# A change to a kernel

A Trainium2 kernel in raw Bass. Each change is traced through the code before it is run; then its result is given, and at the end why.

## The inputs

From the reference program:

~~~python
D_MODEL = 1024
BATCH = 1
SEQ = 256
DEPTH = 2
GRID_W = 64
CTX_LEN = 256
N_EVEN = (DEPTH + 1) // 2
N_ODD = DEPTH // 2
HEAD_DIM = 64
ATTN_HEADS = 8
KV_HEADS = 2
GQA_GROUP = ATTN_HEADS // KV_HEADS
WINDOW = 128
ATTN_BLOCK = 128
ROPE_BASE = 10000.0
GMLP_GROUPS = 8
GMLP_DIM = 64
CHUNK = 128
Q_W = ATTN_HEADS * HEAD_DIM
KV_W = KV_HEADS * HEAD_DIM
A_W = GMLP_GROUPS * GMLP_DIM
IN_W = Q_W + 2 * KV_W + 2 * A_W
MIX_W = Q_W + A_W
POOL_WINDOWS = (2, 4, 8, 16)
POOL_GROUPS = 4
POOL_DIM = D_MODEL // POOL_GROUPS
PEER_HEADS = 8
PEER_NKEYS = 128
PEER_EXPERTS = PEER_NKEYS * PEER_NKEYS
PEER_TOPK = 16
PEER_DKEY = 256
PEER_DHALF = PEER_DKEY // 2
PEER_BLOCK = 128
N_MOD = 6
EPS = 1e-6
N_HEADS = D_MODEL // HEAD_DIM
SB_HEADS = N_HEADS // 4
DIL_HEADS = N_HEADS - SB_HEADS
DIL_PATTERNS = ((128, 1), (512, 4), (2048, 16))
DIL_GROUP_HEADS = DIL_HEADS // len(DIL_PATTERNS)
OUT_WIDTH = (SB_HEADS + DIL_GROUP_HEADS) * HEAD_DIM
BLOCK = 128
N_BUCKETS = 32
D_FF = 2816
def setup_inputs(seed=0):
    out = dict(first_inputs(seed))
    for name, value in second_inputs(seed + 1).items():
        if name != "x":
            out[name + "_2"] = value
    return out
def setup_inputs(seed=0):
    import zlib
    import numpy as np
    out = dict(_drawn_inputs(seed))
    spreads = {}
    factors = {'norm1_g': 3.052,
     'attn_sink': 64.0,
     'gmlp_b_s': 4.895,
     'pool_scale': 5.198,
     'attn_q_norm_2': 8.0,
     'attn_k_norm_2': 8.0,
     'rw_w1_2': 8.0,
     'rw_w2_2': 8.0,
     'rw_a0_2': 2.88,
     'rw_a1_2': 3.211,
     'rw_a2_2': 3.201,
     'rw_kk_2': 28.752,
     'rw_lnx_b_2': 23.297,
     'rw_lnx_g_2': 2.943}
    for name, (base, spread) in spreads.items():
        noise = np.random.default_rng([zlib.crc32(name.encode()), seed]).standard_normal(out[name].shape)
        drawn = base * np.exp(spread * noise) if base else spread * noise
        out[name] = __import__('jax').numpy.asarray(drawn.astype(out[name].dtype))
    for name, factor in factors.items():
        out[name] = (out[name] * factor).astype(out[name].dtype)
    return out
~~~

## The kernel

This version passes the check below. Parts that the changes do not touch are left out, as marked.

~~~python
import contextlib
import numpy as np
import concourse.bass as bass
from concourse import mybir
F32 = mybir.dt.float32
U32 = mybir.dt.uint32
F32R = mybir.dt.float32r
ALU = mybir.AluOpType
ACT = mybir.ActivationFunctionType
AX = mybir.AxisListType.X
P = 128
SEQ = 256
# ... lines 13 to 18 left out
HD = 64
# ... lines 20 to 30 left out
BLK = 256
# ... lines 32 to 36 left out
TRIANGLE = 3 * P
RH = 16
C = 32
CH = P // C
# ... lines 41 to 50 left out
CONST_PARTS = [("ident", P), ("pick", 8), ("after", P), ("lt", P), ("le", P), ("ends", CH), ("iota16", 16),
               ("strict", 3 * P), ("window", NT * 512), ("cos", NT * HD), ("sin", NT * HD)]
def layout_constants():
    t = np.arange(SEQ)
    pi = np.arange(P)
    same = (pi[:, None] // C) == (pi[None, :] // C)
    quarter = HD // 4
    inv = np.power(np.float32(10000.0), -np.arange(quarter, dtype=np.float32) / np.float32(quarter))
    row, col = (t // 64).astype(np.float32), (t % 64).astype(np.float32)
    ar, ac = row[:, None] * inv[None, :], col[:, None] * inv[None, :]
    cos = np.concatenate([np.cos(ar), np.cos(ar), np.cos(ac), np.cos(ac)], 1)
    sin = np.concatenate([-np.sin(ar), np.sin(ar), -np.sin(ac), np.sin(ac)], 1)
    window = np.zeros((SEQ, 512), np.float32)
    window[:, :SEQ] = np.where(np.abs(t[:, None] - t[None, :]) <= 128, 0.0, NEG)
    s = pi % C
    lt, le = s[:, None] < s[None, :C], s[:, None] <= s[None, :C]
    odd = (pi // C % 2 == 1)[:, None]
    chunk_mask = np.where(odd, np.concatenate([le, lt], 1), np.concatenate([lt, le], 1))
    def tiles(a):
        return a.reshape(NT, P, -1).transpose(1, 0, 2).reshape(P, -1)
    parts = {
        "ident": np.eye(P), "pick": pi[:, None] == 16 * np.arange(8)[None, :], "after": (pi[:, None] > pi[None, :]),
        "lt": same & (pi[:, None] < pi[None, :]), "le": same & (pi[:, None] <= pi[None, :]),
        "ends": (pi[:, None] // C) == np.arange(CH)[None, :],
        "iota16": np.broadcast_to(np.arange(16), (P, 16)),
        "strict": np.concatenate([pi[:, None] < t[None, :], pi[:, None] < pi[None, :]], 1),
        "window": tiles(window), "cos": tiles(cos), "sin": tiles(sin),
    }
    consts = np.concatenate([np.asarray(parts[n], np.float32) for n, _ in CONST_PARTS], 1)
    bands = np.zeros((len(POOL_WINDOWS), SEQ, SEQ), np.float32)
    for g, w in enumerate(POOL_WINDOWS):
        lo, hi = np.clip(t - w // 2, 0, SEQ), np.clip(t + w // 2, 0, SEQ)
        inside = (t[:, None] >= lo[None, :]) & (t[:, None] < hi[None, :])
        bands[g] = inside / (hi - lo).astype(np.float32)[None, :] - np.eye(SEQ)
    dist = np.arange(512) - (SEQ - 1)
    half = N_BUCKETS // 2
    large = half + (np.log(np.maximum(dist, 1).astype(np.float32) / half) / np.log(MAX_DISTANCE / half)
                    * (N_BUCKETS - half)).astype(np.int32)
    bucket = np.where(dist < half, dist, np.minimum(large, N_BUCKETS - 1))
    onehot = np.zeros((N_BUCKETS + 1, DIL_GROUPS, 512), np.float32)
    for g, (w, r) in enumerate(DIL_PATTERNS):
        ok = (dist >= 0) & (dist % r == 0) & (dist <= w)
        for j in range(512):
            if ok[j]:
                onehot[bucket[j], g, j] = 1.0 / SCALE
            else:
                onehot[N_BUCKETS, g, j] = 1.0
    chunks = np.concatenate([same & (pi[:, None] > pi[None, :]), chunk_mask, lt, le], 1).astype(np.float32)
    bands = bands.reshape(len(POOL_WINDOWS), NT, P, SEQ).transpose(2, 0, 1, 3).reshape(P, -1)
    return {"consts": np.ascontiguousarray(consts), "chunks": chunks, "bands": np.ascontiguousarray(bands), "onehot": onehot,
            "edge_mask": (pi[None, :] == P - 8 + pi[:, None] // TOPK).astype(np.float32)}
class Count:
    def __init__(self, nc, name):
        self.sem, self.n = nc.alloc_semaphore(name), 0
    def up(self, ins, by=1):
        ins.then_inc(self.sem, by)
        self.n += by
        return self.n
class Kit:
    def __init__(self, nc, dram):
        self.nc, self.dram, self.counts, self.taken = nc, dram, {}, 0
        self.bank = [nc.alloc_psum_tensor(f"bank{i}", [P, 512], F32) for i in range(8)]
        self.step = {e: Count(nc, f"{e}_step") for e in ("dve", "act", "pool")}
    def count(self, name):
        if name not in self.counts:
            self.counts[name] = Count(self.nc, name)
        return self.counts[name]
    def sb(self, name, shape, dt=F32):
        self.taken += 1
        return self.nc.sbuf_tensor(f"{name}_{self.taken}", shape, dt)
    def dve(self, ins):
        self.nc.vector.wait_ge(self.step["dve"].sem, self.step["dve"].up(ins))
    def pool(self, ins):
        self.nc.gpsimd.wait_ge(self.step["pool"].sem, self.step["pool"].up(ins))
    def act(self, ins):
        self.nc.scalar.wait_ge(self.step["act"].sem, self.step["act"].up(ins))
    def roots(self, act, jobs):
        ready, made = self.count("variance_ready"), self.count("root_made")
# ... lines 129 to 134 stand in the diff
    def __init__(self, kit):
        nc = kit.nc
        self.ring = nc.alloc_sbuf_tensor("weight_ring", [P, SLOTS, 2048], F32)
        self.landed = [nc.alloc_semaphore(f"block_landed{i}") for i in range(SLOTS)]
        self.multiplied = nc.alloc_semaphore("block_multiplied")
        self.blocks, self.issued, self.used = [], 0, 0
    def add(self, srcs):
        self.blocks += srcs
    def tile(self, b, kc):
        return self.ring[:, b % SLOTS, :].rearrange("p (k n) -> p k n", k=kc)
    def issue(self, sp, upto):
        for b in range(self.issued, min(upto, len(self.blocks))):
            if b >= SLOTS:
                sp.wait_ge(self.multiplied, b - SLOTS + 1)
            src = self.blocks[b]
            dst = self.tile(b, src.shape[1]) if src.shape[1] * src.shape[2] == 2048 else self.ring[:, b % SLOTS, 0:src.shape[2]].unsqueeze(1)
            sp.dma_start(dst, src).then_inc(self.landed[b % SLOTS], 16)
        self.issued = max(self.issued, min(upto, len(self.blocks)))
    def wait(self, pe, b):
        pe.wait_ge(self.landed[b % SLOTS], 16 * (b // SLOTS + 1))
def bcast(row, n):
    return row.partition_broadcast(P).rearrange("p a n -> p (a n)")
def columns(w):
    return [w[b].rearrange("p (k n) -> p k n", k=KD) for b in range(w.shape[0])]
class ModRows:
    MULTIPLIED = [(0, 2), (0, 4), (1, 1), (1, 0)]
    SUMMED = [(0, 3), (0, 5), (1, 2)]
    LATE = [(1, 3), (1, 4), (1, 5)]
    LINES = MULTIPLIED[0:2] + SUMMED[0:2] + MULTIPLIED[2:] + SUMMED[2:]
    def __init__(self, kit, dram):
        self.kit, self.dram = kit, dram
        self.vectors = self.LINES
        self.chunks = [(l, v, c) for l, v in self.MULTIPLIED for c in range(MOD_CHUNKS)]
        self.halves = len(self.SUMMED) * KD
        self.landed = [kit.count(f"mod_chunk_landed{i}") for i in range(MOD_SLOTS)]
        self.half_landed = [kit.count(n) for n in ("mod_half_landed0", "mod_half_landed1_sb_logw", "mod_half_landed2_sb_after")]
        self.late_landed = self.landed + self.half_landed + [kit.count(n) for n in (
            "columns_landed_late5", "consts_landed_late6", "x_landed_late7")]
        self.multiplied, self.added = kit.count("mod_chunk_multiplied"), kit.count("mod_line_added")
        self.accumulated, self.reduced, self.sum_added = (kit.count(n) for n in (
            "mod_half_accumulated_sb_log", "mod_sum_reduced_sb_kept", "mod_sum_added_quarter_summed"))
        self.biased, self.stored = kit.count("mod_bias_landed"), kit.count("mod_row_stored")
        self.at = {"multiply": 0, "add": 0, "fetch": 0, "accumulate": 0, "half": HALF_SLOTS}
        self.done = []
    def place(self, ring, half_ring, sums, lines, cwide):
        self.ring, self.half_ring, self.sums, self.lines, self.cwide = ring, half_ring, sums, lines, cwide
    def line(self, vector):
        return self.lines[self.LINES.index(vector)]
    def row(self, layer, v):
        return bcast(self.dram["mod_rows"][layer:layer + 1, v * D:(v + 1) * D], D)
    def stored_at(self, vector):
        assert vector in self.done
        return 16 * len(self.done)
    def partial(self, pe, bank, w, c):
        for kk in range(2):
            k = 2 * c + kk
            for j in range(4):
                mm = self.kit.nc.tensor.matmul(bank[32 * j:32 * j + 32, 0:BLK], self.cwide[:, k, :],
                                               w[:, kk, j * BLK:(j + 1) * BLK], start=(k == 0), stop=(k == KD - 1))
        return mm
    def multiply(self, pe, n):
        for b in range(self.at["multiply"], self.at["multiply"] + n):
            v, c = b // MOD_CHUNKS, b % MOD_CHUNKS
            pe.wait_ge(self.landed[b % MOD_SLOTS].sem, 16 * (b // MOD_SLOTS + 1))
            if c == 0 and v >= 1:
                pe.wait_ge(self.added.sem, v)
            self.partial(pe, self.kit.bank[6], self.ring[:, b % MOD_SLOTS, :].rearrange("p (k n) -> p k n", k=2), c) \
                .then_inc(self.multiplied.sem, 1)
        self.at["multiply"] += n
    def reduce(self, pe, i):
        pe.wait_ge(self.accumulated.sem, KD * (i + 1))
        if i:
            pe.wait_ge(self.sum_added.sem, i)
        for j in range(4):
            mm = self.kit.nc.tensor.matmul(self.kit.bank[7][32 * j:32 * j + 32, 0:BLK], self.kit.ones[:, 0:32],
                                           self.sums[:, i % 2, j * BLK:(j + 1) * BLK], start=True, stop=True)
        self.reduced.up(mm)
# ... lines 212 to 299 left out
def opening(kit, dram, rows, bias, xc, hcT, x_hi, x_lo, junk, sc, gains, first_halves):
# ... lines 301 to 313 left out
    with kit.sb("ss", [P, 3, 2 * NT]) as ss, kit.sb("first_rows", [P, 2, BLK]) as part, \
            kit.sb("columns", [P, 5 * KD]) as cols, kit.sb("c_silu", [P, 2, KD]) as cs, nc.Block() as block:
# ... lines 316 to 319 left out
        def _(sp):
            cols_in.up(sp.dma_start(cols[:], dram["columns"]), 16)
            W.issue(sp, 1)
            consts_in.up(sp.dma_start(kit.consts[:], dram["consts"]), 16)
# ... lines 324 to 370 left out
        def _(act):
            act.wait_ge(cols_in.sem, 16)
            siluced.up(nc.scalar.activation(cs[:].rearrange("p v k -> p (v k)"), cols[:, 0:2 * KD], ACT.Silu))
# ... lines 374 to 390 left out
        def _(dve):
# ... lines 392 to 420 left out
            for i in range(2):
                src = kit.bank[7][:, 0:32].rearrange("p (a i j v) -> p a i j v", a=2, i=2, j=4)[:, :, i]
                bias_col = cols[:, 2 * KD:4 * KD].rearrange("p (a j i) -> p a j i", a=2, i=2)[:, :, :, i]
# ... lines 424 to 426 left out
            ready.up(nc.vector.scalar_tensor_tensor(out=gains[:], in0=sc[:, 1], scalar=1.0,
                                                    in1=cols[:, 4 * KD:5 * KD].unsqueeze(2).to_broadcast([P, KD, 2]),
# ... lines 429 to 443 left out
def first_block(kit, dram, rows, vec, bias, shared):
# ... lines 445 to 451 left out
    with contextlib.ExitStack() as stack:
# ... lines 453 to 482 left out
        bank = lambda b: kit.bank[b % 2][:, :].rearrange("p (t n) -> p t n", t=2)
# ... lines 484 to 488 left out
        with nc.Block() as block:
# ... lines 490 to 746 left out
            def _(dve):
# ... lines 748 to 822 left out
                def low_cat(j):
                    T, k = TURNS[j]
                    dve.wait_ge(cat_high.sem, ch0 + j + 1)
                    there = slice(T * P, (T + 1) * P)
                    cat_low.up(nc.vector.tensor_tensor(x_lo[:, k:k + 4, there], kit.bank[TURN_BANKS[j]][:, :].rearrange("p (n t) -> p n t", n=4),
                                                       x_hi[:, k:k + 4, there].bitcast(F32), ALU.subtract))
                def add_gated(j):
                    dve.wait_ge(W.multiplied, b0 + nb + j + 1)
                    cols = slice(j * BLK, (j + 1) * BLK)
                    if j == 0:
                        dve.wait_ge(gate_in.sem, gi0 + 16)
                    ins = nc.vector.tensor_tensor(tmp[:], bank(j), g1[:, cols].unsqueeze(1).to_broadcast([P, NT, BLK]), ALU.mult)
                    projected.up(ins)
                    dve.wait_ge(projected.sem, pr0 + j + 1)
                    kit.dve(nc.vector.tensor_tensor(x[:, :, cols], x[:, :, cols], tmp[:], ALU.add))
# ... lines 838 to 916 left out
def experts(kit, dram, rows, vec, late_bias, shared):
# ... lines 918 to 973 left out
    with kit.sb("rows", [P, ROW_SLOTS, 2 * D]) as ring, kit.sb("keysT", [P, 2, P]) as keysT, \
# ... lines 975 to 1015 left out
        edge_picks = slice((PH - EARLY) * TOPK, PH * TOPK)
# ... lines 1017 to 1093 left out
        def _(pe):
# ... lines 1095 to 1124 left out
            def spread_row(n):
                _, stage, part = SPREAD[n // 2]
                here = slice(32 * (part + n % 2), 32 * (part + n % 2) + 32)
# ... lines 1128 to 1265 left out
        def _(act):
# ... lines 1267 to 1274 left out
            def take_query(q):
# ... lines 1276 to 1282 left out
                here = slice(tiles[0] * P, (tiles[-1] + 1) * P)
# ... lines 1284 to 1322 left out
            for j, (L, hh, T, k, kind) in enumerate(slots):
                n = hh * TOPK + k
                r, eye = slice(0, SHORT if kind == PART else P), kit.ident
                its_dot, its_gate, its_weight = (a[r, T, n:n + 1] for a in (dot, gate, weight))
                if kind == EDGE:
                    e, eye = slice(hh - (PH - EARLY), hh - (PH - EARLY) + 1), mask
# ... lines 1329 to 1450 left out
        def _(dve):
# ... lines 1452 to 1513 left out
            def finish(T, last, factor):
                dve.wait_ge(summed.sem, su0 + last + 1)
                for half, bank in enumerate(sums(last)):
                    cols = slice(half * 512, (half + 1) * 512)
                    made = nc.vector.tensor_tensor(out[:, cols], bank[:, :], factor[:, cols], ALU.mult)
# ... lines 1519 to 1527 left out
            def mix(T):
# ... lines 1529 to 1532 left out
                for i in range(2):
                    cols = slice(i * 512, (i + 1) * 512)
                    made = nc.vector.tensor_tensor(out[:, cols], kit.bank[2 + i][:, :], pool_scale[:, cols], ALU.mult)
# ... lines 1536 to 1552 left out
            for j, (L, hh, T, k, kind) in enumerate(slots):
                s, n = j % ROW_SLOTS, hh * TOPK + k
                r = slice(0, SHORT if kind == PART else P)
# ... lines 1556 to 1699 left out
        for j, (values, indices, data, spare, _) in enumerate(jobs):
# ... lines 1701 to 1730 left out
    def __init__(self, kit, halves, gain, banks, pieces, behind=True):
        self.kit, self.halves, self.gain, self.banks, self.pieces, self.behind = kit, halves, gain, banks, pieces, behind
# ... lines 1733 to 1768 left out
        self.kit.nc.scalar.activation(self.halves.root, self.halves.squares, ACT.Sqrt, scale=1.0 / D, bias=self.kit.eps) \
# ... lines 1770 to 1783 left out
        self.kit, self.halves, self.nb, self.b0 = kit, halves, nb, kit.weights.used
# ... lines 1785 to 1797 left out
        w, hi, _ = self.halves.block(self.kit, g)
# ... lines 1799 to 1803 left out
class FeedForward(SplitBlocks):
# ... lines 1805 to 1842 left out
    def up_products(self, pe, f, reg=None, late=None):
        nc, W, halves = self.kit.nc, self.kit.weights, self.halves
        for v in range(2):
# ... lines 1846 to 1853 left out
            for s, k in order:
# ... lines 1855 to 1859 left out
                cols = slice(s * P, (s + 1) * P)
                nc.tensor.matmul(bank[:, :], w_hi[:, k, cols], halves.pair[:, k, :], start=(k == 0), stop=False, skip_group_check=True)
                mm = nc.tensor.matmul(bank[:, SEQ:2 * SEQ], w_lo[:, k, cols], halves.hi[:, k, :], start=False, stop=(k == KD - 1),
# ... lines 1863 to 1880 left out
        kit, nc = self.kit, self.kit.nc
# ... lines 1882 to 1930 left out
        kit, nc, halves = self.kit, self.kit.nc, self.halves
# ... lines 1932 to 1998 left out
        return self.kit.nc.vector.scalar_tensor_tensor(out=xs, in0=self.kit.bank[4 + 2 * T + half][:, :],
                                                       scalar=self.halves.half[:, T:T + 1], in1=xs, op0=ALU.mult, op1=ALU.add)
def halves_of(kit, stack, shared=()):
# ... lines 2002 to 2050 left out
class Attention:
# ... lines 2052 to 2057 left out
        self.kit, self.halves, self.project = kit, halves, project
# ... lines 2059 to 2095 left out
    def side(self, j):
        return slice(j % 2 * HD, (j % 2 + 1) * HD)
# ... lines 2098 to 2104 left out
        kit = self.kit
# ... lines 2106 to 2146 left out
        bank = self.kit.bank[hh % 2]
        after, ones, ident = (self.steps[:, i] for i in range(3))
# ... lines 2149 to 2162 left out
        bank = self.kit.bank[self.SCORE_BANKS[n % 4]]
# ... lines 2164 to 2167 left out
    def mix(self, pe, n):
# ... lines 2169 to 2172 left out
        for kt in range(NT):
            v_high, v_low = (v[:, kt, g, j // 2 * P:(j // 2 + 1) * P] for v in (self.v_high, self.v_low))
            queries, cols = slice(kt * P, SEQ), slice(kt * SEQ, (kt + 2) * P if kt == 0 else TRIANGLE)
            for i, (v, p) in enumerate(((v_low, p_high), (v_high, p_low), (v_high, p_high))):
                mm = self.kit.nc.tensor.matmul(out[:, queries], v, p[:, cols], start=(g == 0 and kt == 0 and i == 0 and j < 2),
                                               stop=(g == DIL_GROUPS - 1 and kt == NT - 1 and i == 2), skip_group_check=True)
        mm.then_inc(self.mixed.sem, 1)
    def stick_mix(self, pe):
        for hh in range(SB_HEADS):
            pe.wait_ge(self.exped.sem, self.at["exped"] + 8 + hh + 1)
            out = self.kit.bank[1][self.side(hh), hh // 2 * SEQ:(hh // 2 + 1) * SEQ]
            for kt in range(NT):
                cols = slice(0, SEQ) if kt == 0 else slice(SEQ, TRIANGLE)
                mm = self.kit.nc.tensor.matmul(out[:, kt * P:SEQ], self.sb_v[:, kt, hh * HD:(hh + 1) * HD], self.lg[:, hh, cols],
# ... lines 2187 to 2233 left out
    def cat_parts(self, which):
        parts = [(self.kit.bank[1], slice(0, P), slice(0, 2))] if which else [(self.kit.bank[(4, 6)[j]], self.side(j), slice(2, 4)) for j in range(2)]
        return [(bank[a, :].rearrange("p (c n) -> p c n", c=2), self.c_high[a, cols], self.c_low[a, cols]) for bank, a, cols in parts]
    def make_cat_high(self, act, which):
        act.wait_ge(self.mixed.sem, self.at["mixed"] + 12 + which)
        for source, high, _ in self.cat_parts(which):
# ... lines 2240 to 2245 left out
        nc, kit = self.kit.nc, self.kit
# ... lines 2247 to 2252 left out
        nc, kit = self.kit.nc, self.kit
# ... lines 2254 to 2259 left out
        nc, kit = self.kit.nc, self.kit
# ... lines 2261 to 2279 left out
        nc, kit = self.kit.nc, self.kit
# ... lines 2281 to 2289 left out
        self.kit.nc.vector.scalar_tensor_tensor(out=lg, in0=z, scalar=0.0, in1=lg, op0=ALU.max, op1=ALU.add).then_inc(self.softened.sem, 1)
# ... lines 2291 to 2567 left out
def time_mix(kit, dram, out):
    sb = kit.sb
    with sb("R", [P, NT, D]) as R:
        with sb("K", [P, NT, D]) as K, sb("V", [P, NT, D]) as V, sb("A", [P, NT, D]) as A, \
                sb("KK", [P, NT, D]) as KK, sb("G", [P, NT, D]) as G, sb("bonus", [P, NT, RH]) as bonus, \
                sb("chunk_decay", [P, KD, NT, CH]) as PC:
# ... lines 2574 to 2746 left out
def wkv(kit, dram, R, K, V, A, KK, L, G, wide_in, rows, chunks, Kd, turned1, twa, tgb, st, bonus, PC):
    nc, W = kit.nc, kit.weights
    CT, NS, HALF = NT * CH, NT * RH, 8 * HD
    rate = float(np.exp(-0.5))
    chunk = lambda c: slice(c * C, (c + 1) * C)
    other = lambda c: chunk(c + 1 - c % 2 * 2)
    pair = lambda c: slice(c // 2 * 2 * C, c // 2 * 2 * C + 2 * C)
    side = lambda hh: slice(hh % 2 * HD, (hh % 2 + 1) * HD)
    cols = lambda hh: slice(hh * HD, (hh + 1) * HD)
    by_tile = lambda a: a.rearrange("p (t n) -> p t n", t=NT)
    slot = lambda i: W.ring[:, (i + SLOTS // 2) % SLOTS, :]
    up, down, before, rest = (by_tile(slot(i)) for i in (3, 1, 2, 0))
# ... lines 2759 to 2787 left out
    within, within_out, kv, kv_out = (kit.count(n) for n in ("within_made", "within_copied", "kv_made", "kv_copied"))
    made, made_act, made_dve = kit.count("w_made"), kit.count("w_copied_act"), kit.count("w_copied_dve")
    read, filled, written, grown, shown = (kit.count(n) for n in ("state_read", "u_filled", "state_products", "state_grown", "state_shown"))
    shared, drained, first_done = kit.count("u_shared"), kit.count("shares_drained"), kit.count("first_tile_done")
    with kit.sb("arT", [P, NT, 2 * KD, 5, C]) as arT, \
# ... lines 2793 to 2827 left out
        steps = [(n, n // CH, n % CH) for n in range(CT)]
        @block.sync
        def _(sp):
# ... lines 2831 to 2833 left out
            for T in range(NT):
                sp.wait_ge(within_out.sem, 4 * (T + 1))
                sp.wait_ge(masked_k.sem, 2 * NT)
                for c in range(CH):
# ... lines 2838 to 2846 left out
            sp.wait_ge(grown.sem, 2 * (CT - 1))
            W.issue(sp, W.used + SLOTS)
        @block.tensor
        def _(pe):
# ... lines 2851 to 2857 left out
            for T in range(NT):
                tokens = slice(T * P, (T + 1) * P)
                for i in range(2):
                    half = slice(i * 512, (i + 1) * 512)
                    for rows_of, bank in ((slice(0, 64), 4), (slice(64, P), 0)):
# ... lines 2863 to 2889 left out
            def grams(T, keys, j, bank, columns_of):
                for half in range(2):
                    wait_placed(pe, j, half)
                for hh in range(RH):
                    for c in range(CH):
                        mm = nc.tensor.matmul(kit.bank[bank + hh % 2][chunk(c), hh // 2 * 2 * C:(hh // 2 + 1) * 2 * C],
                                              keys[T][side(hh), hh // 2, chunk(c)], columns_of(T, hh, c), start=True, stop=True)
                    if hh // 2 == KD - 1:
                        grams_made.up(mm)
            for j in range(4):
                flip(j)
            grams(0, BT, 2, 0, first_a)
            flip(4)
            flip(5)
            pe.wait_ge(innered.sem, 4)
            grams(1, BT, 5, 2, first_a)
            flip(6)
            grams(0, KT, 6, 6, block_of)
            flip(7)
            pe.wait_ge(masked_a.sem, 2)
            grams(1, KT, 7, 0, block_of)
            pe.wait_ge(masked_a.sem, 4)
            for q in range(4):
                if q == 2:
                    for half in range(2):
                        wait_placed(pe, 7, half)
                summed.up(nc.tensor.matmul(kit.bank[2 + q][:, :], chunks[:, 0:P], quarter(L, q), start=True, stop=True))
            pe.wait_ge(exped.sem, 11)
            for k in range(KD):
                for T in range(NT):
                    n = (k * NT + T) * CH
                    mm = nc.tensor.matmul(kit.bank[2][:, n:n + CH], L[:, T, k * P:(k + 1) * P], kit.ends, start=True, stop=True)
            summed.up(mm)
            pe.wait_ge(exped.sem, 15)
            for T in range(NT):
                pe.wait_ge(masked_k.sem, 2 * T + 2)
                for half in range(2):
                    for hh in range(8 * half, 8 * half + 8):
                        for c in range(CH):
                            mm = nc.tensor.matmul(kit.bank[own_banks[T][c % 2 * 2 + half]][pair(c), hh % 8 * HD:(hh % 8 + 1) * HD],
                                                  GK[chunk(c), T * RH + hh, :], V[chunk(c), T, cols(hh)],
                                                  start=True, stop=True, tile_position=(c * C, c // 2 * 2 * C))
                    within.up(mm)
            for T in range(NT):
                pe.wait_ge(k_state.sem, T + 1)
                pe.wait_ge(within_out.sem, 4 * (T + 1))
                for hh in range(RH):
                    for c in range(CH):
                        mm = nc.tensor.matmul(kit.bank[own_banks[T][c]][side(hh), hh // 2 * HD:(hh // 2 + 1) * HD], K[chunk(c), T, cols(hh)],
                                              V[chunk(c), T, cols(hh)], start=True, stop=True, tile_position=(c * C, hh % 2 * HD))
                kv.up(mm)
            def w2(T, b, halves=(0, 1)):
                for half in halves:
                    for hh in range(8 * half, 8 * half + 8):
                        for c in range(CH):
                            mm = nc.tensor.matmul(kit.bank[b + half][chunk(c), hh % 8 * HD:(hh % 8 + 1) * HD],
                                                  inv[chunk(c), T * RH + hh, :], own(c)[chunk(c), T, cols(hh)], start=True, stop=True,
                                                  tile_position=(c * C, c * C))
                    made.up(mm)
            def w1(T, chunks_of, b):
                for hh in range(RH):
                    for i, c in enumerate(chunks_of):
                        mm = nc.tensor.matmul(kit.bank[b + i][side(hh), hh // 2 * C:(hh // 2 + 1) * C], KK[chunk(c), T, cols(hh)],
                                              inv[chunk(c), T * RH + hh, :], start=True, stop=True,
                                              tile_position=(c * C, hh % 2 * HD))
                made.up(mm)
            def write(T, c):
                for g in range(2):
                    if (T, c) == (0, 0):
                        pe.wait_ge((made_act, made_dve)[g].sem, 1)
                    else:
                        pe.wait_ge(filled.sem, 4 * (T * CH + c - 1) + 2 * g + 2)
                    for hh in range(8 * g, 8 * g + 8):
                        mm = nc.tensor.matmul(kit.bank[4 + g][side(hh), hh % 8 // 2 * HD:(hh % 8 // 2 + 1) * HD], A[chunk(c), T, cols(hh)],
                                              WU[chunk(c), T, cols(hh)], start=True, stop=True, tile_position=(c * C, hh % 2 * HD))
                    written.up(mm)
            def carry(half):
                nc.tensor.matmul(kit.bank[6 + half][:, :], kit.ident, GV[:, 1, half * HALF:(half + 1) * HALF], start=True, stop=True)
            def share(T, half, chunks_of):
                for hh in range(8 * half, 8 * half + 8):
                    for c in chunks_of:
                        mm = nc.tensor.matmul(kit.bank[6 + half][chunk(c), hh % 8 * HD:(hh % 8 + 1) * HD],
# ... lines 2972 to 2977 stand in the diff
            w1(0, range(CH), 0)
            pe.wait_ge(a_state.sem, NT)
            write(0, 0)
            for n, T, c in steps[1:]:
                if n == 1:
                    pe.wait_ge(made_act.sem, 3)
                    pe.wait_ge(made_dve.sem, 3)
                if n == CH:
                    pe.wait_ge(made_act.sem, 5)
                    pe.wait_ge(made_dve.sem, 5)
                if n == CH + 2:
                    pe.wait_ge(made_act.sem, 6)
                    pe.wait_ge(made_dve.sem, 6)
                for g in range(2):
                    pe.wait_ge(grown.sem, 2 * n - 1 + g)
                    if n >= 2:
                        pe.wait_ge(shown.sem, 4 * (n - 2) + 2 * g + 2)
                    for hh in range(8 * g, 8 * g + 8):
# ... lines 2996 to 3001 stand in the diff
                    pe.wait_ge(made_act.sem, n + 2)
                    pe.wait_ge(made_dve.sem, n + 2)
                    w1(1, (0, 1) if n == 2 else (2, 3), 6)
                if n == CH:
                    pe.wait_ge(made_act.sem, 6)
                    pe.wait_ge(made_dve.sem, 6)
                if n in (CH, CH + 1):
# ... lines 3009 to 3014 stand in the diff
            pe.wait_ge(own_in.sem, 16 * CT)
            for half in range(2):
                carry(half)
                share(1, half, range(CH - 1))
            pe.wait_ge(filled.sem, 4 * (CT - 1))
            for half in range(2):
                share(1, half, (CH - 1,))
            pe.wait_ge(innered.sem, 6)
            pe.wait_ge(late_in.sem, 16 * 7)
            pe.wait_ge(shown.sem, 4 * (CT - 1))
            for i in range(2):
                half = slice(i * 512, (i + 1) * 512)
                for T in range(NT):
                    nc.tensor.matmul(kit.bank[2 * T + i][:, :], tg[:, T * P:(T + 1) * P], g2[:, half], start=True, stop=False)
                for j in range(4):
                    to = slice(j % 2 * 64, j % 2 * 64 + 64)
                    mm = nc.tensor.matmul(kit.bank[j // 2 * 2 + i][to, :], tgb[32 * j:32 * j + 32, :], g2b[32 * j:32 * j + 32, half],
                                          start=False, stop=True, tile_position=(32 * j, j % 2 * 64))
                outer.up(mm)
        @block.scalar
        def _(act):
            def exps(dst, T, banks, sign, first):
                for i in range(2):
                    act.wait_ge(summed.sem, first + i)
                    exped.up(nc.scalar.activation(quarter(dst, 2 * T + i), kit.bank[banks + i][:, :], ACT.Exp, scale=sign * rate))
            act.wait_ge(inner.sem, 2)
            innered.up(nc.scalar.activation(twa[0:64, :], kit.bank[0][0:64, 0:SEQ], ACT.Tanh))
            innered.up(nc.scalar.activation(twa[64:P, :], kit.bank[1][64:P, 0:SEQ], ACT.Copy))
            for m, dst in enumerate((L, A)):
                for T in range(NT):
                    act.wait_ge(biased.sem, 4 * T + 2 * m + 2)
                    rated.up(nc.scalar.activation(dst[:, T], dst[:, T], ACT.Sigmoid))
            def place_next(n):
                for _ in range(n):
                    j, half = on_act[len(did)]
                    did.append((j, half))
                    act.wait_ge(turned.sem, 2 * j + half + 1)
                    place(nc.scalar.copy, placed, j, half)
            did = []
            def exp_before(T):
                act.wait_ge(biased.sem, 8 + 2 * T + 2)
                exped.up(nc.scalar.activation(before[:, T], before[:, T], ACT.Exp, scale=-rate))
            act.wait_ge(biased.sem, 10)
            exps(up, 0, 4, -1.0, 1)
            exps(down, 0, 4, 1.0, 1)
            exp_before(0)
            act.wait_ge(biased.sem, 12)
            exps(up, 1, 6, -1.0, 3)
            act.wait_ge(inner.sem, 4)
            innered.up(nc.scalar.copy(tg[:], kit.bank[2][:, 0:SEQ]))
            innered.up(nc.scalar.copy(tgb[:], kit.bank[3][:, 0:64]))
            place_next(2)
            exps(down, 1, 6, 1.0, 3)
            place_next(2)
            exp_before(1)
            place_next(len(on_act) - 4)
            for T in range(NT):
                exps(rest, T, 2 + 2 * T, -1.0, 5 + 2 * T)
            act.wait_ge(summed.sem, 9)
            exped.up(nc.scalar.activation(PC[:].rearrange("p k t c -> p (k t c)"), kit.bank[2][:, 0:KD * CT], ACT.Exp, scale=-rate))
            for T in range(NT):
                for half in range(2):
                    act.wait_ge(within.sem, 2 * T + half + 1)
                    for i, dst in enumerate((XE, XO)):
                        within_out.up(nc.scalar.copy(dst[:, T, half * HALF:(half + 1) * HALF],
                                                     kit.bank[own_banks[T][2 * i + half]][:, :]))
            for n, T, c in steps:
                act.wait_ge(kv.sem, T + 1)
                kv_out.up(nc.scalar.copy(KV[:, n], kit.bank[own_banks[T][c]][:, :]))
            act.wait_ge(a_state.sem, NT)
            def evacuate(n, dst, src):
                act.wait_ge(made.sem, n)
                made_act.up(nc.scalar.copy(dst, src))
            evacuate(1, WU[:, 0, 0:HALF], kit.bank[6][:, :])
            for c in (0, 2):
                evacuate(3, w1_part(0, c), by_pair(c))
            act.wait_ge(cleared.sem, 3)
            for n, T, c in steps[1:]:
                for g in range(2 if n < CT - 1 else 0):
                    act.wait_ge(grown.sem, 2 * n - 1 + g)
# ... lines 3095 to 3106 left out
                if n in (CH, CH + 1):
                    i = n - CH
# ... lines 3109 to 3118 left out
        def _(dve):
# ... lines 3120 to 3130 left out
            for T in range(NT):
                for m, dst in enumerate((L, A)):
                    for i in range(2):
                        half = slice(i * 512, (i + 1) * 512)
# ... lines 3135 to 3197 left out
            def grow(n):
                for g in range(2):
# ... lines 3200 to 3202 left out
                    grown.up(tt(S[:, 4 * g:4 * g + 4], KVp[:, n, 4 * g:4 * g + 4],
# ... lines 3204 to 3216 left out
            dve.wait_ge(kv_out.sem, CT)
# ... lines 3218 to 3245 left out
            def apply_gate(T):
                for i in range(2):
                    half = slice(i * 512, (i + 1) * 512)
# ... lines 3249 to 3254 left out
            for i in range(2):
                h = slice(i * HALF, (i + 1) * HALF)
# ... lines 3257 to 3266 left out
        def _(pool):
# ... lines 3268 to 3273 left out
            pool.wait_ge(kv_out.sem, CT)
            for n in range(1, CT - 1):
                for g in range(2):
                    a = slice(4 * g, 4 * g + 4)
# ... lines 3278 to 3282 left out
                if n in (CH - 1, CH):
                    pool.wait_ge(late_in.sem, 16 * 7)
                    kit.pool(gtt(V[:, n - CH + 1], V[:, n - CH + 1], ln[:, 1], ALU.add))
                if n == CH + 1:
                    pool.wait_ge(shown.sem, 4 * (CH - 1))
# ... lines 3288 to 3291 left out
def mix_out_to_end(kit, dram, R, out):
# ... lines 3293 to 3299 left out
    with contextlib.ExitStack() as stack:
# ... lines 3301 to 3311 left out
        with nc.Block() as block:
            @block.sync
            def _(sp):
# ... lines 3315 to 3317 left out
                for q, piece in enumerate(QUARTERS):
                    T, half = piece[0][0], q // 2
                    cols = slice(half * 512, (half + 1) * 512)
                    sp.wait_ge(added.sem, a0 + q + 1)
                    stored.up(sp.dma_start(out[0, T * P:(T + 1) * P, cols], x[:, T, cols]), 16)
# ... lines 3323 to 3347 left out
                blocks.make_high(act, 0)
                for j, (T, k) in enumerate(jobs):
                    act.wait_ge(turned.sem, t0 + j + 1)
                    nc.scalar.copy(place(r_hi, T, k), source(j)).then_inc(high.sem, 1)
                for b in range(1, 4):
                    blocks.make_high(act, b)
                layer.make_high(act, 0)
                layer.make_high(act, 1)
                turn.make_high(act, range(KD))
                for T in range(NT):
                    turn.square(act, T, junk)
                turn.root(act)
                layer.activate(act)
            @block.vector
            def _(dve):
                def add(b):
                    dve.wait_ge(W.multiplied, blocks.b0 + b + 1)
                    c = slice(b * BLK, (b + 1) * BLK)
                    nc.vector.tensor_tensor(x[:, :, c], x[:, :, c], kit.bank[4 + b][:, :].rearrange("p (t n) -> p t n", t=2), ALU.add) \
                        .then_inc(turn.added.sem, 1)
                blocks.make_low(dve, 0)
                for j, (T, k) in enumerate(jobs):
                    dve.wait_ge(high.sem, i0 + j + 1)
                    nc.vector.tensor_tensor(place(r_lo, T, k), source(j), place(r_hi, T, k).bitcast(F32), ALU.subtract).then_inc(low.sem, 1)
                for b in range(1, 4):
                    blocks.make_low(dve, b)
                    add(b - 1)
                layer.make_low(dve, 0)
                turn.make_low(dve, range(4))
                add(3)
                layer.make_low(dve, 1)
                turn.make_low(dve, range(4, KD))
                turn.invert(dve)
                layer.place_factor(dve)
                layer.hide(dve)
                for q in range(4):
                    layer.add(dve, q).then_inc(added.sem, 1)
def plan_weights(W, dram):
    W.add([dram["mod_w"][0, v, c].rearrange("p (k n) -> p k n", k=2) for v in range(2) for c in range(MOD_CHUNKS)])
    blocks = columns(dram["attn_in_w"][0])
    W.add([blocks[i] for i in IN_ORDER])
    W.add(columns(dram["attn_out_w"][0]))
    W.add(columns(dram["peer_w_q"][0]))
    W.add([dram["edge_mask"].rearrange("p (o n) -> p o n", o=1)])
    W.add([dram["bands"].rearrange("p (k n) -> p k n", k=KD)])
    W.add([dram["pool_w"].rearrange("p (k n) -> p k n", k=KD)])
    W.add([dram["norm_rows"].rearrange("p (o n) -> p o n", o=1)])
    W.add(columns(dram["peer_w_q"][1]))
    W.add(ffn_blocks(dram, 0, 0))
    blocks = columns(dram["attn_w_in_2"][0])
    W.add([blocks[i] for i in ATTENTION_ORDER])
    wo = dram["attn_w_out_2"][0].rearrange("(k p) n -> p k n", p=P)
    W.add([wo[:, :, 0:512], wo[:, :, 512:1024]])
    W.add(ffn_blocks(dram, 0, 1))
    W.add(ffn_blocks(dram, 1, 0))
    for n in ("rw_wr_2", "rw_wk_2", "rw_wv_2"):
        W.add(columns(dram[n][0]))
    W.add(columns(dram["rw_wo_2"][0]))
    W.add(ffn_blocks(dram, 1, 1))
def build(nc, dram, out):
    kit = Kit(nc, dram)
    kit.x = nc.alloc_sbuf_tensor("x_res", [P, NT, D], F32)
    kit.h = nc.alloc_sbuf_tensor("h", [P, NT, D], F32)
    kit.hT = nc.alloc_sbuf_tensor("hT", [P, KD, SEQ], F32)
    kit.ones = nc.alloc_sbuf_tensor("ones", [P, P], F32)
    kit.eps = nc.alloc_sbuf_tensor("eps", [P, 1], F32)[:]
    kit.gains = nc.alloc_sbuf_tensor("gain_columns", [P, 7, KD], F32)
    kit.consts = nc.alloc_sbuf_tensor("const_table", [P, sum(n for _, n in CONST_PARTS)], F32)
    at = {}
    o = 0
    for name, n in CONST_PARTS:
        at[name] = kit.consts[:, o:o + n]
        o += n
    kit.pick = at["pick"]
    kit.ident, kit.after, kit.lt, kit.le, kit.ends, kit.iota16 = (at[n] for n in ("ident", "after", "lt", "le", "ends", "iota16"))
    kit.strict = at["strict"]
# ... lines 3424 to 3429 stand in the diff
    with kit.sb("halves_a", [P, 2, 2048], F32R) as halves_a, kit.sb("halves_b", [P, 2, 2048], F32R) as halves_b:
        shared = (halves_a, halves_b)
        with kit.sb("vectors", [P, 4, D]) as vec:
            with kit.sb("c_wide", [P, KD, 32]) as cwide:
                bias = dram["mod_bias"].rearrange("j (v n) -> j v n", n=BLK)
                with kit.sb("mod_ring", [P, MOD_SLOTS, KD * BLK]) as ring, kit.sb("half_ring", [P, HALF_SLOTS, D]) as half_ring, \
                        kit.sb("mod_line", [P, 3, BLK]) as line:
                    early = vec[:, 0, :].rearrange("p (s n) -> p s n", n=BLK)
                    sums = kit.hT[:].rearrange("p k n -> p (k n)").rearrange("p (a n) -> p a n", a=2)
                    rows.place(ring, half_ring, sums, [early[:, v] for v in range(4)] + [line[:, v] for v in range(3)], cwide)
                    first_block(kit, dram, rows, vec, [(early[0:P:32, :, :], early[:], bias[:, 0:4]),
                                                       (line[0:P:32, :, :], line[:], bias[:, 4:7])], shared)
                experts(kit, dram, rows, vec, bias[:, 7:10], shared)
        second_block_start(kit, dram, shared)
    time_mix(kit, dram, out)
BLOCKED = ["attn_in_w", "attn_out_w", "peer_w_q", "ffn_w_gate_2", "ffn_w_up_2", "attn_w_in_2", "rw_wr_2", "rw_wk_2",
           "rw_wv_2", "rw_wo_2"]
INPUTS = ["x", "ctx", "mod_w", "mod_b", "norm1_g", "norm2_g", "attn_in_w", "attn_out_w", "attn_sink",
          "gmlp_w_s", "gmlp_b_s", "pool_w", "peer_w_q", "final_g",
          "ffn_w_gate_2", "ffn_w_up_2", "ffn_w_down_2", "mix_norm_2", "rel_bias_2", "attn_w_in_2",
          "attn_w_out_2", "rw_w0_2", "rw_a0_2", "rw_g2_2", "rw_kk_2", "rw_ka_2", "rw_rk_2", "rw_wr_2", "rw_wk_2",
          "rw_wv_2", "rw_wo_2", "rw_lnx_g_2", "rw_lnx_b_2"]
def kernel(**inputs):
    import numpy as _np
    import concourse.bacc as _bacc
    from concourse.bass_utils import run_bass_kernel_spmd as _run
    nc = _bacc.Bacc("TRN2", target_bir_lowering=False, num_devices=1)
    arrays, dram = {}, {}
    for name in INPUTS:
        a = inputs[name]
        if name == "mod_w":
            a = a.reshape(2, MOD_CHUNKS, 2, P, N_MOD, D).transpose(0, 4, 1, 3, 2, 5).reshape(2, N_MOD, MOD_CHUNKS, P, 2 * D)
        elif name in BLOCKED:
            a = a.reshape(a.shape[:-2] + (KD, P, a.shape[-1] // BLK, BLK))
            a = _np.moveaxis(a, -2, -4).swapaxes(-3, -2).reshape(a.shape[:-4] + (-1, P, KD * BLK))
        elif name == "pool_w":
            a = a.reshape(KD, P, BLK).transpose(1, 0, 2).reshape(P, KD * BLK)
        elif name == "ffn_w_down_2":
            a = a.reshape(a.shape[:-2] + (FF_BLOCKS, 2, P, D)).swapaxes(-3, -2).reshape(a.shape[:-2] + (FF_BLOCKS, P, 2 * D))
        a = _np.ascontiguousarray(a)
        arrays[f"in_{name}"] = a
        dram[name] = nc.dram_tensor(f"in_{name}", a.shape, mybir.dt.from_np(a.dtype), kind="ExternalInput").ap()
    rows = _np.concatenate([inputs["peer_down"], inputs["peer_up"]], axis=-1).reshape(-1, 2 * D)
    arrays["in_peer_rows"] = rows
    dram["peer_rows"] = nc.dram_tensor("in_peer_rows", rows.shape, F32, kind="ExternalInput").ap()
    vectors = _np.concatenate([inputs["c"].reshape(-1), inputs["c_ctx"], inputs["mod_b"][0, 0:2 * D], inputs["norm1_g"][0]])
    order = ModRows.LINES + ModRows.LATE
    arrays["in_peer_keysT"] = _np.ascontiguousarray(inputs["peer_sub_keys"].transpose(0, 3, 1, 2))
    dram["peer_keysT"] = nc.dram_tensor("in_peer_keysT", arrays["in_peer_keysT"].shape, F32, kind="ExternalInput").ap()
    bias = _np.stack([inputs["mod_b"][l, v * D:(v + 1) * D].reshape(4, BLK) for l, v in order], 1)
    arrays["in_mod_bias"] = _np.ascontiguousarray(bias.reshape(4, -1))
    dram["mod_bias"] = nc.dram_tensor("in_mod_bias", arrays["in_mod_bias"].shape, F32, kind="ExternalInput").ap()
    arrays["in_columns"] = _np.ascontiguousarray(vectors.reshape(-1, P).T)
    dram["columns"] = nc.dram_tensor("in_columns", arrays["in_columns"].shape, F32, kind="ExternalInput").ap()
    side_by_side = lambda a: a.reshape(KD, P, -1).transpose(1, 0, 2).reshape(P, -1)
    arrays["in_low_rank"] = _np.concatenate(
        [side_by_side(inputs["rw_w1_2"][0]), side_by_side(inputs["rw_a1_2"][0]),
         _np.concatenate([inputs["rw_w2_2"][0], inputs["rw_a2_2"][0]], 0)], 1)
    arrays["in_low_rank_g"] = _np.ascontiguousarray(side_by_side(inputs["rw_g1_2"][0]))
    arrays["in_mixT"] = _np.ascontiguousarray(inputs["rw_mix_2"].reshape(6 * KD, P).T)
    gains = _np.concatenate([inputs["ffn_norm_2"].reshape(-1), inputs["mix_norm_2"].reshape(-1), inputs["final_g"]])
    arrays["in_gain_columns"] = _np.ascontiguousarray(gains.reshape(-1, P).T)
    arrays["in_pool_rows"] = _np.ascontiguousarray(inputs["pool_scale"].reshape(2, D // 2))
    norm_rows = _np.zeros((4, 32, D // 2), _np.float32)
    norm_rows[:, 0] = _np.concatenate([inputs["norm1_g"][1], inputs["norm2_g"][1]]).reshape(4, D // 2)
    arrays["in_norm_rows"] = norm_rows.reshape(P, D // 2)
    heads = _np.stack([_np.tile(inputs[n].reshape(-1), 2) for n in ("attn_q_norm_2", "attn_k_norm_2")], 1)
    arrays["in_head_gains"] = _np.ascontiguousarray(heads)
    for name in ("low_rank", "low_rank_g", "mixT", "gain_columns", "pool_rows", "norm_rows", "head_gains"):
        dram[name] = nc.dram_tensor(f"in_{name}", arrays[f"in_{name}"].shape, F32, kind="ExternalInput").ap()
    for name, a in layout_constants().items():
        arrays[f"in_{name}"] = a
        dram[name] = nc.dram_tensor(f"in_{name}", a.shape, F32, kind="ExternalInput").ap()
    for name, shape, dt in (("bias_scratch", (DIL_HEADS, 512), F32), ("mod_rows", (2, N_MOD * D), F32), ("edge_h", (8, D), F32),
                            ("edge_idx", (3, 8, TOPK), U32), ("edge_gate", (3, 8, TOPK), F32)):
        dram[name] = nc.dram_tensor(name, shape, dt, kind="Internal").ap()
# ... lines 3506 to 3509 left out
~~~

## The check

Each version is built for the chip and then run in the instruction-level simulator with its race detector on. The run must end, and the outputs must be finite and agree with the reference within bounds. A version can fail by a data race, a semaphore race, a deadlock, NaN or inf, wrong values, a read of memory that it has not written, or a refusal by the build. The simulator fills memory that was never written with NaN and refuses most reads of bytes that still belong to an earlier tile. The race detector takes semaphore waits and drains, with what follows from them, as order. Queue order serves between TensorE's matmuls and transposes, except in the row-tile case below; on another engine it does not order a compute instruction's write after an earlier compute instruction's read, whatever the distance. It also counts as data races, when nothing orders them, two engines on one PSUM bank and 32-partition quadrant, reads included; two matmuls from different row tiles of one tiling mode into one bank and quadrant; and two Pool instructions in which different Q7 cores both read or both write the same 16 partitions, the cores being counted from each operand's start partition. A wait on an engine's compute instruction covers its earlier compute instructions. Most reads of SBUF or PSUM bytes last written under another tensor's name are refused, padding included.

## Change 1, to the kernel above

~~~diff
--- before.py
+++ after.py
@@ -129,6 +129,9 @@
         for i, (dst, src) in enumerate(jobs):
             act.wait_ge(ready.sem, made.n + 1)
             made.up(self.nc.scalar.activation(dst, src, ACT.Sqrt))
+    def keep_clock(self, bank, times, cols=slice(0, 512)):
+        for _ in range(times):
+            self.nc.tensor.matmul(bank[:, cols], self.busy[:, 0:P], self.busy[:, cols], start=True, stop=True)
     def load(self, eng, dst, src, slow=False):
         self.count("loaded").up(eng.dma_start(dst, src, allow_slow_non_contiguous=slow), 16)
 class Weights:
@@ -2972,6 +2975,8 @@
                                               GA[chunk(c), T * RH + hh, C:], WU[chunk(c), T, cols(hh)],
                                               start=(T == 0), stop=True, tile_position=(c * C, c * C), skip_group_check=True)
                 shared.up(mm)
+            pe.wait_ge(kv_out.sem, CH)
+            kit.keep_clock(kit.bank[2], 8)
             pe.wait_ge(kv_out.sem, CT)
             pe.wait_ge(solved.sem, 1)
             w2(0, 6)
@@ -2996,6 +3001,7 @@
                         mm = nc.tensor.matmul(kit.bank[2 * g + hh % 2][pair(c), hh % 8 // 2 * HD:(hh % 8 // 2 + 1) * HD],
                                               block_of(T, hh, c), S[side(hh), hh // 2, :], start=True, stop=True)
                     read.up(mm)
+                kit.keep_clock(kit.bank[4], 3, slice(256, 512))
                 if n == 1:
                     w2(1, 6, (0,))
                 if n in (2, 3):
@@ -3009,6 +3015,7 @@
                     share(0, n - CH, range(CH))
                 if n < CT - 1:
                     write(T, c)
+                    kit.keep_clock(kit.bank[5], 3, slice(256, 512))
                 if n == 1:
                     w2(1, 6, (1,))
             pe.wait_ge(drained.sem, 2)
@@ -3424,6 +3431,7 @@
     kit.window = at["window"].rearrange("p (t n) -> p t n", t=NT)
     kit.cos = at["cos"].rearrange("p (t n) -> p t n", t=NT)
     kit.sin = at["sin"].rearrange("p (t n) -> p t n", t=NT)
+    kit.busy = kit.consts[:, P + 8:P + 8 + 2 * P].bitcast(mybir.dt.bfloat16)
     kit.weights = Weights(kit)
     plan_weights(kit.weights, dram)
     rows = ModRows(kit, dram)
~~~

### Trace

1. The hunks, in order.
   - `Kit.keep_clock` adds plain matmuls `busy[:, 0:P]` by `busy[:, cols]` into `bank[:, cols]`, with `start=True, stop=True` and no semaphore.
   - In `wkv`, before `w2(0, 6)`: a wait `kv_out >= CH` and eight full-width matmuls into bank 2.
   - In the step loop, after the read products: three matmuls into bank 4, columns 256:512.
   - After `write(T, c)`: three matmuls into bank 5, columns 256:512.
   - In `build`: `kit.busy`, a bf16 view of `kit.consts[:, 136:392]`.

2. Operand legality. P + 8 = 136 is where "after" begins, behind ident (128) and pick (8). The 256 fp32 columns cover "after" and "lt" and become 512 bf16 columns. Stationary is 128 x 128 and moving is 128 x 512 or 128 x 256. Output is at most 512 fp32, one bank. The halves of fp32 0.0 and 1.0 are 0x0000 and 0x3F80, so every value is finite. The table is written by `sp.dma_start(kit.consts[:], dram["consts"])` under the same tensor, long before `wkv`, and `kit.ends` from that table already feeds a PE matmul earlier in the block. Start and byte alignment are sound.

3. Bank 2, eight matmuls. Is anyone still reading it? Its earlier readers here are the `rest` exps and the PC exp. Their count is 2+2+1+2+2+1+2+2+1 = 15, and `pe.wait_ge(exped.sem, 15)` covers them. Then come the T = 0 and T = 1 products, placed by `own_banks`, whose lines are left out. The T = 0 products wait only for `masked_k >= 2`, which clears the grams in banks 6 and 7. Banks 0 and 1 belong to the T = 1 grams and clear at 4. Bank 2 among the T = 0 banks fits that, and `kv_out >= 4` covers exactly those four copies. The unprinted tuple leaves this unproved, but nothing printed contradicts it. `w1(0, range(CH), 0)` later overwrites bank 2 with its own `start=True`.

4. Bank 4 in the loop. `write` with g = 0 fills columns `hh % 8 // 2 * HD`, that is 0:256, so columns 256:512 carry no wanted data. The bank and quadrants are nevertheless shared with whoever reads the state product. At n = 1 the PE has waited for `grown >= 1` and `grown >= 2` before this point; at n = 4 for 7 and 8; at n = 7 for 13 and 14. Both growth steps of n have therefore finished reading banks 4 and 5. For n = 1 to 6 the next reader of bank 4 comes only after the following `write` raises `written`, and that completion covers the earlier bank 4 matmuls; n = 7 has no `write`, and no reader of bank 4 follows it in this block. This placement is ordered on both sides.

5. Bank 5 after `write(T, c)`. Does the same closure hold? In `write`, g = 1 puts its products in bank 4 + 1 = 5 and ends with `written.up(mm)`. The three new matmuls follow that increment into bank 5, all 128 partitions, and carry no increment. For n = 1, `written` reaches 4 with the last product of `write(T, c)`. VectorE's `grow(1)`, g = 1, adds that product into `S[:, 4:8]` and raises `grown` to 4. Its wait lines are left out. The producer's signal for this product is `written`, and it fires before the new matmuls.

6. Could a later PE signal hold VectorE back? After the bank 5 matmuls at n = 3, the PE goes to n = 4 and stops at `grown >= 7`, then at `grown >= 8` after the g = 0 read products. The g = 1 read products and their signal come only after `grown >= 8`, so growth cannot depend on them. A wait by g = 1 on the g = 0 `read` of the new step would be the only cover, and the state dependency needs only the previous step's g = 1 read. The same holds for n = 5 and 6; n = 7 has no `write`. At n = 1, `w2(1, 6, (1,))` raises `made` behind the bank 5 matmuls, but VectorE waits for that count only after `grow(1)`.

7. Do disjoint columns rescue it? No. The Trainium skill's page "PSUM — Partial Sum Buffer" says that a TensorE write and a VectorE access in one bank and quadrant collide even at disjoint columns. Semaphore guarding must therefore go by bank and quadrant. The new matmuls write columns 256:512 while VectorE reads 0:256 of the same bank and quadrants.

8. Remaining places. Column values are untouched, so no number changes in the sequential view. The added wait `kv_out >= CH` precedes the existing `kv_out >= CT` and is met by copies that need no later PE work, so no cycle arises. No SBUF is allocated.

9. Weighing. The bank 5 matmuls stand behind the signal that releases their bank's reader, on every step from n = 1 to n = 6, and nothing printed orders them with that read. Bank 2 is a lesser doubt. The forecast is a PSUM bank conflict between TensorE and VectorE on bank 5, reported as a data race.

Verdict before the run: it fails with a data race (chance of passing: 7 in 100).

### Result

The version failed with a data race.

~~~text
PsumBankConflict: PSUM bank conflict (core 0): DVE READ(bank5) and the earlier PE WRITE(bank5) both use PSUM bank 5, partitions 0-31, and nothing orders them: the earlier instruction is PE instruction #8453 and engine DVE is only synchronized with PE instructions through #8450.
Prior Instruction I-20039 :  PE Matmult out=[dt.float32@bank5_set+256:[[512, 128], [1, 256]]] in=[dt.bfloat16@const_table_set+528:[[4408, 128], [1, 256]], dt.bfloat16@const_table_set+272:[[4408, 128], [1, 128]]] start_tensor_calc=True stop_tensor_calc=True tile_size=(128, 128) tile_position=(0, 0) 
Current Instruction I-21019 : DVE TensorTensor wait:S[state_products]>=4 out=[dt.float32@state_82_set+256:[[512, 128], [1, 256]]] in=[dt.float32@weight_ring_set+8960:[[12288, 128], [1, 256]], dt.float32@bank5_set:[[512, 128], [1, 256]]] op=AluOpType.add  update:S[state_grown]++1
~~~

## Trying a fix

Step 5 found this fault. PE #8450 is the signalled end of `write`; #8453 is the last of three bank 5 matmuls behind it. `I-21019` waits only for `state_products>=4` and reads bank 5. The matmuls must precede `write(T, c)`, behind `grown >= 2 * n`.

~~~diff
--- before.py
+++ after.py
@@ -3015,6 +3015,6 @@
                     share(0, n - CH, range(CH))
                 if n < CT - 1:
+                    kit.keep_clock(kit.bank[5], 3, slice(256, 512))
                     write(T, c)
-                    kit.keep_clock(kit.bank[5], 3, slice(256, 512))
                 if n == 1:
                     w2(1, 6, (1,))
~~~

At step n the PE has already passed `grown >= 2 * n`, so the previous read of bank 5 is over. The next read waits for the `written` increment of `write`, now behind the three matmuls, for n = 1 to 6. Columns 0:256, counts and space stay unchanged. The remaining risk is a conflict in a later step with a reader on a left-out line. Chance of passing: 90 in 100.

The patched version passed the check.

The run confirms that three bank 5 matmuls before `write(T, c)` pass the check; it was not made on a chip. The patch cures the fault and adds no wait. Every added matmul is kept, but those three no longer fill the PE's wait for the next growth, and now stand ahead of the product that growth needs. That the adds at n = 2 to 6 wait for `written` in the same way rests on left-out lines.

## Why change 1 failed

The deciding rule is that bank and quadrant count, not columns. It stands in the check's description and on the Trainium skill's page "PSUM — Partial Sum Buffer".

Before the change, `write` raised `written` with its last matmul into bank 5, and the PE's next matmul into that bank came only after the next step's `grown` waits.

A chip run was not made. By that same page an overlap raises `PSUM_COLLISION` and mostly gives the reader wrong data, here on its way into state `S`, so the result on a chip would be at risk whenever the two coincide.

The trace in hindsight. The forecast was right. Step 5 decided it by placing the bank 5 matmuls behind the `written` increment; steps 6 and 7 excluded a later signal and the disjoint columns as cover. The counts hold on recount: 15 for `exped`, 7 and 8 for `grown` at n = 4, and `written` at 4 after n = 1.

Step 3 names too few earlier readers of bank 2: among others, ScalarE's copy into `tg` reads it as well, but it precedes the last of the 15 exps on that engine, so the `exped` wait covers it too. Step 3 rested on the left-out `own_banks`, and step 5 on the left-out wait lines of `grow`; the message now shows that wait as `state_products` >= 4. The patched version keeps the bank 2 and bank 4 matmuls where the change put them, so the check accepts both. The message names only the pair at `written` 4; conflicts at the later steps up to n = 6 are likely in the failing version.

To carry over. When filler matmuls are added after a product, check what orders them with each access by another engine to the same PSUM bank and quadrant, before and after them; a semaphore increment that stands ahead of them does not cover them. Disjoint columns in that bank give no protection.
